# A change to a kernel

A Trainium2 kernel in raw Bass. Each change is traced through the code before it is run; then its result is given, and at the end why.

## The inputs

From the reference program:

~~~python
D_MODEL = 1024
BATCH = 1
SEQ = 1024
DEPTH = 1
D_MIX = D_MODEL
C_CONV = D_MIX // 4
C_POOL = D_MIX // 4
C_ATTN = D_MIX - C_CONV - C_POOL
DIFF_HEADS = 4
DIFF_HEAD_DIM = C_ATTN // (2 * DIFF_HEADS)
CONV_WIDTH = 31
POOL_WINDOWS = (2, 4, 8, 16)
POOL_GROUP = C_POOL // len(POOL_WINDOWS)
N_IN = 2 * C_CONV + C_POOL + 3 * C_ATTN
N_EXPERT_GROUPS = 4
EXPERTS_PER_GROUP = 4
N_EXPERTS = N_EXPERT_GROUPS * EXPERTS_PER_GROUP
D_EXPERT = D_MODEL // 4
MOE_TOP_K = 2
ATTN_BLOCK = 128
NORM_EPS = 1e-6
DEPTH_2 = 2
PLE_DIM = 256
EPS = 1e-6
MLA_HEADS = 4
MLA_Q_RANK = 384
MLA_KV_RANK = 256
MLA_NOPE = 128
MLA_ROPE = 64
MLA_V = 128
MLA_WIDTH = MLA_HEADS * MLA_V
ROPE_THETA = 10000.0
Q_BLOCK = 128
GLA_HEADS = 4
GLA_DK = 64
GLA_DV = 128
GLA_WIDTH = GLA_HEADS * GLA_DV
GLA_GATE_RANK = 16
GLA_TAU = 16.0
GLA_CHUNK = 64
D_MIX_2 = MLA_WIDTH + GLA_WIDTH
D_IN = sum(IN_SPLITS)
_drawn_inputs = setup_inputs
def setup_inputs(seed=0):
    out = dict(first_inputs(seed))
    for name, value in second_inputs(seed + 1).items():
        if name != "x":
            out[name + "_2"] = value
    return out
def setup_inputs(seed=0):
    import zlib
    import numpy as np
    out = dict(_drawn_inputs(seed))
    spreads = {}
    factors = {'conv_b': 3.333,
     'conv_ln_g': 4.686,
     'conv_ln_b': 5.549,
     'conv_pw_b': 3.004,
     'pool_scale': 4.021,
     'q_norm_g': 4.034,
     'k_norm_g': 3.552,
     'attn_sub_norm_g': 2.822,
     'router_g_b': 7.978,
     'router_e_b': 8.0,
     'ln_mix_2': 3.304,
     'mla_q_norm_2': 8.0,
     'mla_kv_norm_2': 8.0,
     'gla_b_gate_fwd_2': 4.463,
     'gla_b_gate_bwd_2': 4.271,
     'gla_out_norm_2': 6.697,
     'ple_norm_2': 8.0,
     'final_norm_2': 2.791}
    for name, (base, spread) in spreads.items():
        noise = np.random.default_rng([zlib.crc32(name.encode()), seed]).standard_normal(out[name].shape)
        drawn = base * np.exp(spread * noise) if base else spread * noise
        out[name] = __import__('jax').numpy.asarray(drawn.astype(out[name].dtype))
    for name, factor in factors.items():
        out[name] = (out[name] * factor).astype(out[name].dtype)
    return out
~~~

## The kernel

This version passes the check below. Parts that the changes do not touch are left out, as marked.

~~~python
from contextlib import ExitStack
import numpy as np
import concourse.bass as bass
from concourse import mybir
F32 = mybir.dt.float32
F32R = mybir.dt.float32r
I32 = mybir.dt.int32
U32 = mybir.dt.uint32
ALU = mybir.AluOpType
ACT = mybir.ActivationFunctionType
AX = mybir.AxisListType
ds = bass.ds
P = 128
S = 1024
D = 1024
NT = S // P
KD = D // P
HALF = 512
# ... lines 19 to 32 left out
C_CQ, C_CKV, C_KR, C_GA, C_GQ, C_GK, C_GV, C_LR, C_GG = 0, 384, 640, 704, 1216, 1472, 1728, 2240, 2272
# ... lines 34 to 37 left out
V_AG, V_FG, V_CB, V_LG, V_LB, V_PB, V_PS, V_QG, V_KG, V_SG, V_CW = 0, 8, 16, 18, 20, 22, 24, 26, 27, 28, 29
NV1 = V_CW + 2 * TAPS
L_MIX, L_PLE, L_QN, L_KVN, L_GB, L_GO = 0, 8, 16, 19, 21, 25
# ... lines 41 to 57 left out
class Chain:
    def __init__(self, eng, semaphore, base=0):
        self.eng, self.semaphore, self.base, self.n = eng, semaphore, base, 0
    def link(self, ins):
        self.n += 1
        ins.then_inc(self.semaphore, 1)
        self.eng.wait_ge(self.semaphore, self.base + self.n)
def settle(eng, semaphore):
    eng.sem_inc(semaphore, 1)
def accumulate(pe, o, pairs):
    last = len(pairs) - 1
    for i, (l, r) in enumerate(pairs):
        mm = pe.matmul(o, l, r, start=(i == 0), stop=(i == last))
    return mm
def accumulate_split(pe, o, parts, before=None):
    last = len(parts) - 1
    for i, (lh, ll, rh, rl) in enumerate(parts):
# ... lines 75 to 78 left out
        mm = pe.matmul(o, ll, rh, start=False, stop=(i == last))
    return mm
def program(nc, A, out):
    ctx = ExitStack()
    with ctx:
        def sb(name, shape, dt=F32):
            return ctx.enter_context(nc.sbuf_tensor(name, shape, dt))
        def sem(name):
            return ctx.enter_context(nc.semaphore(name))
        def sems(name, n):
            return [sem(f"{name}{i}") for i in range(n)]
# ... lines 90 to 92 left out
        MIX = sb("MIX", [P, KD, S])
        WF = sb("WF", [P, 4, KD, P])
        WT = sb("WT", [P, 2, KD, HALF])
        X = sb("X", [P, 10240])
        xn = sb("xn", [P, 2, D])
# ... lines 98 to 102 left out
        X_at = big + 3 * row + 4 * 4 * KD * P + 4 * 2 * KD * HALF
        WF_at, WT_at = big + 3 * row, big + 3 * row + 4 * 4 * KD * P
# ... lines 105 to 109 left out
        wu_hi = nc.alloc_sbuf_tensor_at("WU_hi", [P, 2, KD, P], F32R, offset=X_at + 4 * 9 * S)
        Hr = nc.alloc_sbuf_tensor_at("H_lo", [P, NT, KD, P], F32R, offset=big)
        cq_hi = nc.alloc_sbuf_tensor_at("CQ_hi", [P, 3, S], F32R, offset=WT_at)
        cq_lo = nc.alloc_sbuf_tensor_at("CQ_lo", [P, 3, S], F32R, offset=X_at)
        uq_hi = [nc.alloc_sbuf_tensor_at("UQa_hi", [P, 3, 2 * P], F32R, offset=WF_at + 4 * 3328),
                 nc.alloc_sbuf_tensor_at("UQb_hi", [P, 3, 2 * P], F32R, offset=X_at + 4 * 5 * S)]
        uq_lo = [nc.alloc_sbuf_tensor_at("UQa_lo", [P, 3, 2 * P], F32R, offset=WF_at + 4 * 2048),
                 nc.alloc_sbuf_tensor_at("UQb_lo", [P, 3, 2 * P], F32R, offset=WF_at)]
        PTr = [nc.alloc_sbuf_tensor_at("PTa", [P, 2, KD, 2 * P], F32R, offset=WT_at + 4 * 4 * S),
               nc.alloc_sbuf_tensor_at("PTb", [P, 2, KD, 2 * P], F32R, offset=X_at + 4 * 6 * S)]
        w1_hi = [(nc.alloc_sbuf_tensor_at("W1a_hi", [P, 4, HALF], F32R, offset=X_at + 4 * 8 * S),
# ... lines 121 to 126 stand in the diff
        vec2 = sb("vec2", [P, LAYERS + 1, NV2])
        vl = sb("vl", [P, NV2])
        kc = sb("kc", [P, NK])
        eps = sb("eps", [P, 1])
        mhalf = sb("mhalf", [P, 8])
        ss = sb("ss", [P, 8])
        rs = sb("rs", [P, 8])
        stat = sb("stat", [P, 64])
# ... lines 135 to 141 stand in the diff
        ps = ctx.enter_context(nc.psum_tensor("ps", [P, 8, HALF], F32))
        psf = ps[:, :, :].rearrange("p b n -> p (b n)")
        def bank(b, n=HALF, at=0):
            return ps[:, b, at:at + n]
        def quads(b):
            return ps[:, b, :].rearrange("p (c n) -> p c n", n=P)
# ... lines 148 to 154 left out
        WTf = WT[:, :, :, :].rearrange("p s k n -> p (s k n)")
        WFf = WF[:, :, :, :].rearrange("p s k n -> p (s k n)")
        def slot(flat, i, n=1):
            return flat[:, i * S:(i + n) * S]
# ... lines 159 to 229 left out
        q_dup = [slot(X, 0), slot(X, 1)]
        k_dup = [slot(X, 2), slot(X, 3)]
        cum, la, gt, q_in, sqg = (slot(X, i) for i in range(4, 9))
        wgs = small[:, :].rearrange("p (h n) -> p h n", h=4)
        refs, lasts, decay = (marks[:, 16 * i:16 * i + 16] for i in range(3))
        k_in = slot(WTf, 0)
        q_even, q_odd = slot(WTf, 2), slot(WTf, 3)
        kv = slot(WTf, 4, 2).rearrange("p (c v) -> p c v", c=NCH)
        st = slot(WTf, 6, 2).rearrange("p (c v) -> p c v", c=NCH)
        ks, Asum, Af, Ab = (MIX[:, i, :] for i in range(4))
        kv_pairs = kv.rearrange("p (t r) v -> p t r v", r=2)
# ... lines 241 to 247 stand in the diff
        c_q = [slot(X, i) for i in range(3)]
        c_kv = [slot(X, 3), slot(X, 4)]
        kr = slot(X, 5)
        sq_q = [slot(X, 6), slot(X, 7), slot(WTf, 0)]
        sq_kv = [xn[:, 1, :], slot(X, 8)]
        r_q, r_kv = slot(WTf, 4), slot(X, 6)
# ... lines 254 to 256 left out
        rot = WTf[0:64, 3 * S:3 * S + HALF]
        p_tok = slot(WFf, 0, 2).rearrange("p (t c) -> p t c", t=NT)
        wpp = slot(WFf, 2, 2).rearrange("p (c n) -> p c n", c=2)
        pT = slot(X, 4, 2).rearrange("p (c t) -> p c t", c=2)
        sgp = slot(WFf, 0).rearrange("p (b n) -> p b n", b=2)
        fgain = rope[:, :]
        krr = slot(X, 8)
# ... lines 264 to 270 stand in the diff
                UNITS += [("gv", h, C_GV + h * P, P), ("gg", h, C_GG + h * P, P)]
        UNITS += [("cq", i, C_CQ + i * P, P) for i in range(3)] + [("ckv", i, C_CKV + i * P, P) for i in range(2)]
# ... lines 273 to 279 stand in the diff
        STEPS = 4 * NT + 2
        for g in range(STEPS):
            if g // NT + 1 < 4 and g < 4 * NT:
                FILLS.append(("p", g // NT + 1, g % NT))
# ... lines 284 to 288 left out
        const_in, ag_in, idready = sem("const_in"), sem("ag_in"), sem("idready")
        n_ss, n_rs, n_xn = sem("n_ss"), sem("n_rs"), sem("n_xn")
        n_tp, n_ht = sem("n_tp"), sem("n_ht")
        pool_chain, dve_chain, act_chain = sem("pool_chain"), sem("dve_chain"), sem("act_chain")
        b_w, b_ready, b_evac = sems("b_w", 3), sem("b_ready"), sems("b_evac", 2)
        p_ready = sem("p_ready")
        c_w, c_ready, c_evac = sems("c_w", 2), sem("c_ready"), sem("c_evac")
        c_red, c_rs, c_qn, c_tp, c_tev = (sem(n) for n in ("c_red", "c_rs", "c_qn", "c_tp", "c_tev"))
        cv_dve, pool_d = sem("cv_dve"), sem("pool_d")
        pl_ready, pl_evac = sem("pl_ready"), sem("pl_evac")
        ln_pe, ln_dve, ln_act = sem("ln_pe"), sem("ln_dve"), sem("ln_act")
        pw_ready, pw_evac = sem("pw_ready"), sem("pw_evac")
        lam_e, padded = sem("lam_e"), sem("padded")
        pw_in = sem("pw_in")
        s_ready, s_max, s_neg, e_ready, a_ready, t_ready, at_evac, o_ready, o_cp, o_n, ot_ready, ot_evac = (
            sem(n) for n in ("s_ready", "s_max", "s_neg", "e_ready", "a_ready", "t_ready", "at_evac",
                             "o_ready", "o_cp", "o_n", "ot_ready", "ot_evac"))
        wo_w, wo_ready, wo_evac = sems("wo_w", 2), sem("wo_ready"), sem("wo_evac")
        xn_st = sems("xn_st", 2)
        rw_zero, rw_in, rt_ready, rt_cp, rt_tp = (
            sem(n) for n in ("rw_zero", "rw_in", "rt_ready", "rt_cp", "rt_tp"))
        rx, rx_done, rm_ready, rp_ready, slots_set, slots_init, slots_in, experts_set = (
            sem(n) for n in ("rx", "rx_done", "rm_ready", "rp_ready", "slots_set", "slots_init", "slots_in", "experts_set"))
        iotas = sem("iotas")
        m_wgu, m_wd, m_hg, m_sc = (sems(n, 2) for n in ("m_wgu", "m_wd", "m_hg", "m_sc"))
        m_tab, m_tok, m_dst = sem("m_tab"), sem("m_tok"), sem("m_dst")
        m_xt, m_ht, m_gu, m_sg, m_act, m_at, m_aT, m_dn, m_y = (
            sem(n) for n in ("m_xt", "m_ht", "m_gu", "m_sg", "m_act", "m_at", "m_aT", "m_dn", "m_y"))
        h_in = sem("h_in")
        comb = sem("comb")
# ... lines 319 to 324 stand in the diff
        C_DONE = 2 * NT
        cqh_ready, cql_ready, uqh_ready, uql_ready, pt_hi = c_red, c_rs, c_qn, c_tp, c_tev
        u_w, u_ready, u_evac = sems("u_w", 2), sem("u_ready"), sems("u_evac", 2)
        g_pe, g_act, g_dve = sem("g_pe"), sem("g_act"), sem("g_dve")
        GLA_STEPS = {g_pe: [("z", 0)], g_act: [("t", 0), ("e", 0)], g_dve: [("d", 0), ("k", 0), ("q", 0)]}
        for h in range(4):
            more = h < 3
            GLA_STEPS[g_pe] += [("a", h), ("kt", h), ("kv", h)] + [("z", h + 1)] * more + [("o", h), ("ms", h)]
            GLA_STEPS[g_act] += [("ks", h), ("kvc", h)] + [("t", h + 1), ("e", h + 1)] * more + [("sq", h), ("r", h)]
            GLA_STEPS[g_dve] += [("am", h), ("st", h)] + [("d", h + 1), ("k", h + 1), ("q", h + 1)] * more + [("done", h)]
# ... lines 335 to 338 left out
        l_ms, l_r, l_c = sem("l_ms"), sem("l_r"), sem("l_c")
        wh_ready, wl_ready, mx_hi, mx_lo = sem("wh_ready"), sem("wl_ready"), sem("mx_hi"), sem("mx_lo")
        uw, f_ready, f_evac = sems("uw", 2), sem("f_ready"), sems("f_evac", 2)
        a_s, a_neg, a_e, a_p, a_t, a_tev = sem("a_s"), sem("a_neg"), sem("a_e"), sem("a_p"), sems("a_t", 2), sems("a_tev", 2)
        p_in, p_tp, p_ev, pg_ready, pg_sg, pg_evac = sem("p_in"), sem("p_tp"), sem("p_ev"), sem("pg_ready"), sem("pg_sg"), sem("pg_evac")
        f_out, out_st = sem("f_out"), sem("out_st")
        settled = sem("settled")
        block = ctx.enter_context(nc.Block())
        def nt_act(act, N, t, ready, stored=None, squares=None, scale=True):
            if t < NT:
                act.wait_ge(*ready(t))
                if squares is None:
                    act.wait_ge(n_tp, N * NT + (t + 1))
                elif t >= 1:
                    act.wait_ge(n_ss, N * NT + t)
                act.activation(xn[:, t % 2, :] if squares is None else squares, H[:, t, :], ACT.Square, accum_out=ss[:, t:t + 1]).then_inc(n_ss, 1)
            if t >= 1 and scale:
                act.wait_ge(n_rs, N * NT + t)
                act.wait_ge(n_tp, N * NT + t)
                if stored is not None:
                    act.wait_ge(stored[(t - 1) % 2], 16 * ((t - 1) // 2) + 16)
                act.activation(xn[:, (t - 1) % 2, :], H[:, t - 1, :], ACT.Copy, scale=rs[:, t - 1:t]).then_inc(n_xn, 1)
        def nt_pool(pool, chain, N, scale=False):
            for t in range(NT):
# ... lines 363 to 366 left out
                if scale:
                    pool.wait_ge(n_rs, N * NT + t + 1)
                    pool.wait_ge(n_tp, N * NT + t + 1)
                    pool.tensor_scalar(xn[:, t % 2, :], H[:, t, :], rs[:, t:t + 1], None, ALU.mult).then_inc(n_xn, 1)
# ... lines 371 to 376 left out
        def nt_dve(dve, N, t, gain, to=HT):
# ... lines 378 to 449 left out
        def unit_evac(L, u, half):
            return L * NU + (u + 2)
# ... lines 452 to 459 left out
        def _(sp):
# ... lines 461 to 466 left out
            for u in range(6):
                c, kind = u // 3, u % 3
# ... lines 469 to 530 left out
            def load_gu(i, o):
                e, p = expert(i, o), o % 2
                wait_past(sp, m_gu, i * 2 + (o - 1))
                sp.dma_start(WT[:, p, :, 0:DE], A["w_gate"][0, ds(e, 1)].rearrange("a (k p) c -> p (a k) c", p=P)).then_inc(m_wgu[p], 16)
                sp.dma_start(WT[:, p, :, DE:2 * DE], A["w_up"][0, ds(e, 1)].rearrange("a (k p) c -> p (a k) c", p=P)).then_inc(m_wgu[p], 16)
            def load_d(i, o):
                e, p = expert(i, o), o % 2
                wait_past(sp, m_dn, i * 2 + (o - 1))
                sp.dma_start(wd[:, p, :, :], A["w_down"][0, ds(e, 1)].rearrange("a (k p) c -> p (a k) c", p=P)).then_inc(m_wd[p], 16)
# ... lines 540 to 556 left out
            def layer(L):
                win = A["w_in_2"][ds(L, 1)].rearrange("a (k p) c -> p (a k) c", p=P)
                def up_weights(h):
# ... lines 560 to 564 left out
                    sp.dma_start(ukv[s], A["w_ukv_2"][ds(L, 1), :, h * 256:h * 256 + 256].rearrange("a (k p) c -> p (a k) c", p=P)).then_inc(uw[s], 16)
                for u, (kind, i, c0, n) in enumerate(UNITS):
                    if u >= 2:
                        sp.wait_ge(u_ready, L * 2 * NU + 2 * (u - 1))
                        settle(sp, settled)
                    if u == 1:
                        for t in range(NT):
                            sp.wait_ge(h_in, L * NT + (t + 1))
                            settle(sp, settled)
                            sp.dma_start(h_dram[t * P:(t + 1) * P, :], H[:, t, :]).then_inc(h_st[2 * t // NT], 16)
                        sp.wait_ge(h_in, L * NT + NT)
                        settle(sp, settled)
# ... lines 577 to 591 stand in the diff
                    sp.wait_ge(f_ready, L * NF + FI[("p", h - 2, 7)] + 1)
                    up_weights(h)
                sp.wait_ge(f_ready, L * NF + FI[("p", 3, 7)] + 1)
                sp.dma_start(WT[:, 0, :, :], A["w_out_2"][ds(L, 1), :, 0:HALF].rearrange("a (k p) c -> p (a k) c", p=P)).then_inc(wo_w[0], 16)
                sp.wait_ge(f_ready, L * NF + FI[("v", 14, 0)] + 1)
                sp.dma_start(WT[:, 1, :, :], A["w_out_2"][ds(L, 1), :, HALF:D].rearrange("a (k p) c -> p (a k) c", p=P)).then_inc(wo_w[1], 16)
# ... lines 598 to 600 left out
                settle(sp, settled)
# ... lines 602 to 605 left out
                sp.dma_start(p_tok, A["p_2"][ds(L, 1), 0].rearrange("a (t p) c -> p (a t) c", p=P)).then_inc(p_in, 16)
                sp.dma_start(wpp, A["w_ple_proj_2"][ds(L, 1)].rearrange("a (k p) c -> p (a k) c", p=P)).then_inc(p_in, 16)
# ... lines 608 to 612 left out
            sp.dma_start(fgain, A["final_norm_2"].rearrange("(a d) -> a d", a=1).to_broadcast([P, D])).then_inc(row_in, 16)
# ... lines 614 to 618 left out
        def _(pool):
            chain = Chain(pool, pool_chain)
            chain.link(pool.memset(ident[:, :], 0.0))
            pool.affine_select(out=ident[:, :], in_=ident[:, :], pattern=[[-1, P]], compare_op=ALU.not_equal, fill=1.0,
                               base=0, channel_multiplier=1).then_inc(idready, 1)
            pool.memset(ones[:, :], 1.0).then_inc(idready, 1)
# ... lines 625 to 629 left out
            pool.affine_select(out=shared[:, 0:S], in_=shared[:, 0:S], pattern=[[-1, S]], compare_op=ALU.is_ge, fill=NEG,
                               base=S - P, channel_multiplier=1).then_inc(idready, 1)
# ... lines 632 to 640 left out
            for c in range(2):
# ... lines 642 to 649 left out
                for lo, ww in ((0, wA), (64, wB)):
# ... lines 651 to 655 left out
                    last = pool.tensor_tensor(pp[r, 2 * PADP:W0], ww[r, 2 * PADP:W0], pp[r, 2 * PADP:W0], ALU.subtract)
# ... lines 657 to 701 left out
            base = chain.n
            def gather(i, o):
# ... lines 704 to 706 left out
                pool.tensor_copy(tok_of[:, p, 0:1], tabs[:, ds(i * 2 + o, 1), 0:1].rearrange("p a c -> p (a c)")).then_inc(m_tok, 1)
# ... lines 708 to 713 left out
            def scatter(i, o):
# ... lines 715 to 717 left out
                pool.tensor_copy(dst_of[:, p, 0:1], tabs[:, ds(i * 2 + o, 1), 1:2].rearrange("p a c -> p (a c)")).then_inc(m_dst, 1)
# ... lines 719 to 728 left out
            for o in range(3):
                gather(0, o)
            experts(pool, expert_pool)
            pool.wait_ge(v2_in, 16 * 14)
# ... lines 733 to 739 stand in the diff
                    w, n = 1 - u % 2, UNITS[u][3]
                    pool.wait_ge(uh_ready, L * NU + (u + 1))
                    settle(pool, settled)
                    pool.tensor_tensor(WFr[:, w, :, 0:n], WF[:, w, :, 0:n], wu_hi[:, w, :, 0:n].bitcast(F32), ALU.subtract).then_inc(ul_ready, 1)
# ... lines 744 to 756 stand in the diff
                pool.wait_ge(*gla(L, "kt", 3))
                pool.wait_ge(ul_ready, L * NU + 16)
                settle(pool, settled)
                pool.tensor_copy(kr[64:P, :], kr0).then_inc(z_ready, 1)
                pool.wait_ge(z_ready, L * 5 + 3)
# ... lines 762 to 776 stand in the diff
            with nc.allow_non_contiguous_dma(reason="a gain, one value a partition"):
                act.dma_start(vec1[:, V_AG:V_AG + 8], A["attn_norm_g"][0].rearrange("(c p) -> p c", p=P)).then_inc(ag_in, 16)
            for t in range(NT):
                nt_act(act, 0, t, lambda t: (x_in[t], 16), squares=psf[:, 6 * HALF:8 * HALF], scale=False)
# ... lines 781 to 790 left out
            for c in range(2):
# ... lines 792 to 799 left out
                for half in range(2):
                    n = 6 * c + 4 + half
                    act.wait_ge(b_ready, n + 1)
                    act.activation(p_pad[:, c, PADP + half * HALF:PADP + (half + 1) * HALF], bank(n % 2), ACT.Copy).then_inc(b_evac[n % 2], 1)
                    if c == 0:
                        b_hi(act, 3 + half)
            act.drain().then_inc(p_ready, 4)
            act.wait_ge(lam_e, 1)
            act.activation(lam4[:, 2:4], lam4[:, 0:2], ACT.Exp).then_inc(lam_e, 1)
            for n in range(3 * NT):
                act.wait_ge(c_ready, n + 1)
                if n < 2 * NT:
# ... lines 812 to 815 left out
                    act.activation(xn[:, n % 2, 0:HALF], bank(n % 2), ACT.Square).then_inc(c_evac, 1)
                else:
                    act.activation(V1[:, n - 2 * NT, :], bank(n % 2), ACT.Copy).then_inc(c_evac, 1)
# ... lines 819 to 891 left out
            def expert_act(i, o):
                t = i * 2 + o
                if has(i, o - 1):
# ... lines 895 to 897 left out
                    act.activation(actT[:, p, :, :], quads(4)[:, 0:2, :], ACT.Copy).then_inc(m_aT, 1)
# ... lines 899 to 902 left out
                if has(i, o - 1):
                    act.wait_ge(m_dn, t)
                    wait_past(act, m_sc[p], i * 16 + 16 * ((o - 1) // 2))
                    act.activation(yb[:, p, :], psf[:, 6 * HALF:8 * HALF], ACT.Copy).then_inc(m_y, 1)
            experts(act, expert_act)
            for half in range(2):
                act.sem_inc(u_evac[half], 1)
                act.sem_inc(f_evac[half], 1)
            PER = 4 * 2 + 4 + 2
            def rows_hi(act, L, t):
                act.wait_ge(n_ht, ht_ready(L * 2 + 2, t + 1))
                ts = slice(t * P, (t + 1) * P)
                act.activation(HTr[:, :, ts], MIX[:, :, ts], ACT.Copy).then_inc(mx_hi, 1)
# ... lines 916 to 919 left out
            def layer(L):
                hc = Chain(act, act_chain, L * PER)
                def unit_hi(u):
                    w, n = 1 - u % 2, UNITS[u][3]
                    act.wait_ge(u_w[u % 2], L * 16 * W_LAYER[u % 2] + 16 * W_SOFAR[u])
                    act.activation(wu_hi[:, w, :, 0:n], WF[:, w, :, 0:n], ACT.Copy).then_inc(uh_ready, 1)
                act.wait_ge(vl_ready, L + 1)
                act.wait_ge(n_tp, L * 2 * NT + (3 * NT + 1))
# ... lines 928 to 932 left out
                def evac(kind, i, between=None):
                    u = UI[(kind, i)]
                    for half in range(2):
                        hs = slice(half * HALF, (half + 1) * HALF)
                        act.wait_ge(u_ready, L * 2 * NU + 2 * u + half + 1)
# ... lines 938 to 945 stand in the diff
                            dup, scale = (q_dup, 64 ** -0.5) if kind == "gq" else (k_dup, 1.0)
                            for h in range(2):
                                for r in range(2):
                                    o = act.activation(dup[h][64 * r:64 * r + 64, hs], ps[64 * h:64 * h + 64, half, :], ACT.Copy, scale=scale)
                        if kind == "gv":
                            o = act.activation(gv[i % 2][:, hs], bank(half), ACT.Copy)
                        if kind == "gg":
                            o = act.activation(MIX[:, 4 + i, hs], bank(half), ACT.Silu)
                        if kind == "ga":
                            o = act.activation(MIX[:, i, hs], bank(half), ACT.Silu)
                        if kind in ("cq", "ckv"):
                            if (kind, i) == ("cq", 0):
                                act.wait_ge(*gla(L, "q", 3))
                            if (kind, i) == ("ckv", 0):
                                act.wait_ge(hz_ready, L + 1)
                            if (kind, i) == ("ckv", 1):
                                act.wait_ge(*gla(L, "done", 3))
# ... lines 963 to 969 stand in the diff
                            between()
                    if kind == "gv":
                        for half in range(2):
                            act.wait_ge(v_tp, L * 8 + (2 * i + half + 1))
                            act.activation(gv[i % 2][:, half * HALF:(half + 1) * HALF], bank(half), ACT.Copy).then_inc(v_ev, 1)
                def gate(h):
# ... lines 976 to 978 left out
                    for half in range(2):
                        hs, bias = slice(half * HALF, (half + 1) * HALF), vl[:, L_GB + h:L_GB + h + 1]
# ... lines 981 to 984 left out
                    act.activation(gt, gt, ACT.Ln, bias=ones[:, 0:1]).then_inc(g_act, 1)
# ... lines 986 to 1014 left out
                def inv_rms(to, b, width, done):
                    for half in range(2):
                        o = act.activation(to[:, half * HALF:(half + 1) * HALF], bank(b + half), ACT.Ln, scale=1.0 / width, bias=eps[:, 0:1])
                    hc.link(o)
                    act.activation(to, to, ACT.Exp, scale=-0.5).then_inc(done, 1)
# ... lines 1020 to 1036 left out
                    if h < 3:
                        exps(h + 1)
                    square(h)
                    evac(*under[h][2], between=lambda: rms(h))
                evac("ckv", 1)
# ... lines 1042 to 1049 stand in the diff
                def up_hi(h):
                    act.wait_ge(uw[h % 2], L * 128 + 64 * (h // 2) + 64)
                    act.activation(uq_hi[h % 2][:, :, :], uq[h % 2], ACT.Copy).then_inc(uqh_ready, 1)
# ... lines 1053 to 1058 stand in the diff
                    kind, h, j = FILLS[f]
                    if kind != "p" or j in (2, 3):
                        return
                    act.wait_ge(f_ready, L * NF + f + 1)
                    to = HTr[:, 4 * (h % 2) + (0, 0, None, None, 2, 2, 3, 3)[j], (j % 2) * HALF:(j % 2 + 1) * HALF]
                    act.activation(to, bank(f % 2), ACT.Copy).then_inc(fh_ready, 1)
                def weights_hi(i, k):
# ... lines 1066 to 1068 left out
                    act.activation(w_hi[n][:, k, :], WT[:, n, k, :], ACT.Copy).then_inc(wh_ready, 1)
                def mix_hi(t):
                    ts = slice(t * P, (t + 1) * P)
                    act.activation(HTr[:, :, ts], MIX[:, :, ts], ACT.Copy).then_inc(mx_hi, 1)
# ... lines 1073 to 1078 left out
                for g in range(STEPS):
# ... lines 1080 to 1090 left out
                    if 1 <= g <= 4 * NT:
                        q = g - 1
                        G = q // 2
                        if G >= 2 and q % 2 == 0:
                            act.wait_ge(f_ready, L * NF + FI[("v", G - 2, 0)] + 1)
                        for i in range(2):
                            act.wait_ge(a_t[i], L * 4 * NT + q + 1)
                            act.activation(PTr[G % 2][:, 0, 4 * i:4 * i + 4, (q % 2) * P:(q % 2 + 1) * P], quads(6 + i), ACT.Copy).then_inc(pt_hi, 1)
# ... lines 1099 to 1144 left out
        def _(pe):
# ... lines 1146 to 1149 left out
            for u in range(6):
                pe.wait_ge(wl_ready, u + 1)
                for half in range(2):
                    n, hs = 2 * u + half, slice(half * HALF, (half + 1) * HALF)
# ... lines 1154 to 1201 left out
            for g in range(NB + 5):
                if g < NB:
# ... lines 1204 to 1207 left out
                    for j in range((W + HALF - 1) // HALF):
                        w = min(HALF, W - j * HALF)
                        for m in range(2):
                            r = slice(64 * m, 64 * m + 64)
                            mm = pe.matmul(bank(2 * m + j, w), qT[r, h, b * P:(b + 1) * P], kT[r, h, j * HALF:j * HALF + w], start=True, stop=True)
# ... lines 1213 to 1272 left out
            def gate_up(i, o, ks):
# ... lines 1274 to 1278 left out
                for k in ks:
                    mm = pe.matmul(bank(2 + p), hgT[:, p, k, :], WT[:, p, k, :], start=(k == 0), stop=(k == KD - 1))
# ... lines 1281 to 1288 left out
            def down(i, o):
# ... lines 1290 to 1293 left out
                for n in range(2):
                    mm = accumulate(pe, bank(6 + n), [(actT[:, p, k, :], wd[:, p, k, n * HALF:(n + 1) * HALF]) for k in range(2)])
                mm.then_inc(m_dn, 1)
# ... lines 1297 to 1311 left out
            def layer(L):
                def unit(kind, i, between=None):
                    u = UI[(kind, i)]
                    s = u % 2
                    w = 1 - s
                    if u == 0:
                        nt_pe(pe, L * 2 + 2, NT - 1)
                    pe.wait_ge(ul_ready, L * NU + (u + 1))
                    for half in range(2):
                        if u == 0:
                            pe.wait_ge(mx_lo, mx_at(L, 0, (half + 1) * NT // 2 - 1))
                        pe.wait_ge(u_evac[half], L * NU + u + 1)
                        if u >= 1 and UNITS[u - 1][0] == "gv":
                            pe.wait_ge(v_ev, L * 8 + (2 * UNITS[u - 1][1] + half + 1))
                        m, hs = UNITS[u][3], slice(half * HALF, (half + 1) * HALF)
                        mm = accumulate_split(pe, ps[0:m, half, :].rearrange("p (t n) -> p t n", t=4),
                                                  [(wu_hi[:, w, k, 0:m], WFr[:, w, k, 0:m], HTr[:, k, hs].rearrange("p (t n) -> p t n", t=4), Hr[:, 4 * half:4 * half + 4, k, :])
                                                   for k in range(KD)])
                        mm.then_inc(u_ready, 1)
                        if half == 0 and between is not None:
                            between()
                    if kind == "gv":
                        for half in range(2):
                            pe.wait_ge(u_evac[half], unit_evac(L, u, half))
                            for t in range(4):
                                at = (4 * half + t) * P
                                tp = pe.transpose(bank(half, P, t * P), gv[i % 2][:, at:at + P], ident[:, :])
# ... lines 1339 to 1352 stand in the diff
                    if h >= 1:
                        pe.wait_ge(*gla(L, "r", h - 1))
                    for t in range(NT):
                        ts = slice(t * P, (t + 1) * P)
                        for d in range(2):
                            r = slice(64 * d, 64 * d + 64)
                            mm = pe.matmul(bank(2 + 2 * d + t // 4, P, (t % 4) * P), k_in[r, ts], q_in[r, ts], start=True, stop=True)
                    mm.then_inc(g_pe, 1)
# ... lines 1361 to 1365 left out
                def states(h):
# ... lines 1367 to 1369 left out
                    for c in range(NCH):
                        t, par = c // 2, c % 2
                        r, ts = slice(64 * par, 64 * par + 64), slice(t * P, (t + 1) * P)
                        mm = pe.matmul(bank(2 + 2 * par + t // 4, P, (t % 4) * P), ks[r, ts], gv[h % 2][r, ts], start=True, stop=True)
                    mm.then_inc(g_pe, 1)
                def outputs(h):
                    pe.wait_ge(*gla(L, "st", h))
                    for t in range(NT):
                        ts = slice(t * P, (t + 1) * P)
                        mm = accumulate(pe, bank(6 + t // 4, P, (t % 4) * P), [(gv[h % 2][:, ts], Asum[:, ts]),
                                                                             (st[:, 2 * t, :], q_even[:, ts]), (st[:, 2 * t + 1, :], q_odd[:, ts])])
                    mm.then_inc(g_pe, 1)
                def squares(h):
                    pe.wait_ge(*gla(L, "sq", h))
                    for half in range(2):
                        mm = pe.matmul(bank(4 + half), ones[:, :], sqg[:, half * HALF:(half + 1) * HALF], start=True, stop=True)
                    mm.then_inc(g_pe, 1)
# ... lines 1387 to 1390 left out
                unit("gv", 0)
                unit("gg", 0)
                under = ((("gv", 1), ("gg", 1), ("gq", 1)), (("gk", 1), ("gv", 2), ("gg", 2)), (("gv", 3), ("gg", 3), ("cq", 0)), (("cq", 1), ("cq", 2), ("ckv", 0)))
                for h in range(4):
                    inner(h)
                    unit(*under[h][0])
                    states(h)
                    if h < 3:
                        gates(h + 1)
                    unit(*under[h][1])
# ... lines 1401 to 1415 stand in the diff
                def fill(f):
                    kind, h, j = FILLS[f]
                    pe.wait_ge(f_evac[f % 2], L * (NF // 2) + f // 2 + 1)
                    o = bank(f % 2)
                    if kind == "p":
                        s, hs = h % 2, slice((j % 2) * HALF, (j % 2 + 1) * HALF)
# ... lines 1422 to 1424 left out
                        if j < 4:
                            cs = slice((j // 2) * P, (j // 2 + 1) * P)
                            mm = accumulate_split(pe, o, [(uq_hi[s][:, k, cs], uq_lo[s][:, k, cs], cq_hi[:, k, hs], cq_lo[:, k, hs]) for k in range(3)])
                        elif j < 6:
                            mm = accumulate(pe, o, [(ukv[s][:, k, 0:P], c_kv[k][:, hs]) for k in range(2)])
                        else:
                            for t in range(4):
                                ts = slice((4 * (j % 2) + t) * P, (4 * (j % 2) + t + 1) * P)
                                mm = accumulate(pe, bank(f % 2, P, t * P), [(c_kv[k][:, ts], ukv[s][:, k, P:2 * P]) for k in range(2)])
                    else:
                        G = h
# ... lines 1436 to 1442 left out
                        mm = accumulate_split(pe, bank(f % 2, 2 * P), [(HTr[:, s + 3, k * P:(k + 1) * P], Hlo[:, s + 1, k * P:(k + 1) * P], PTr[G % 2][:, 0, k, :], PTr[G % 2][:, 1, k, :])
                                                                       for k in range(KD)])
                    mm.then_inc(f_ready, 1)
# ... lines 1446 to 1451 left out
                for g in range(STEPS):
                    if g < 4 * NT:
# ... lines 1454 to 1460 left out
                        for half in range(2):
                            hs = slice(half * HALF, (half + 1) * HALF)
# ... lines 1463 to 1468 left out
                            mm = pe.matmul(o, HTr[:, s + 1, qs], kr_lo[:, hs], start=False, stop=True)
# ... lines 1470 to 1525 left out
        def _(dve):
# ... lines 1527 to 1577 left out
            for n in range(2 * NT + 2):
# ... lines 1579 to 1597 left out
                if n >= 2:
                    q = n - 2
                    dve.wait_ge(c_tp, q + 1)
                    to, gc = (qT, V_QG) if q < NT else (kT, V_KG)
# ... lines 1602 to 1604 left out
            for half in range(2):
                hs = slice(half * HALF, (half + 1) * HALF)
# ... lines 1607 to 1610 left out
            for half in range(2):
                hs = slice(half * HALF, (half + 1) * HALF)
# ... lines 1613 to 1786 left out
            base = chain.n
            PER = 166
            def layer(L):
                hc = Chain(dve, dve_chain, L * (PER or 0) + base)
# ... lines 1791 to 1819 left out
                def products(h):
                    dve.wait_ge(*gla(L, "e", h))
                    dve.wait_ge(z_ready, L * 5 + 1)
                    for half in range(2):
                        dve.wait_ge(u_evac[half], unit_evac(L, UI[("gk", h // 2)], half))
# ... lines 1825 to 1859 left out
                def finish(h):
                    dve.wait_ge(*gla(L, "r", h))
                    for half in range(2):
                        dve.wait_ge(u_evac[half], unit_evac(L, UI[("gg", h)], half))
                    for half in range(2):
                        hs = slice(half * HALF, (half + 1) * HALF)
                        o = dve.tensor_tensor(sqg[:, hs], bank(6 + half), sqg[:, hs], ALU.mult)
                    hc.link(o)
                    dve.scalar_tensor_tensor(out=MIX[:, 4 + h, :], in0=sqg, scalar=vl[:, L_GO:L_GO + 1], in1=MIX[:, 4 + h, :], op0=ALU.mult, op1=ALU.mult).then_inc(g_dve, 1)
                def rotate(to, src, hs, tmp):
                    dve.tensor_tensor(tmp, src[64:P, :], rope[64:P, hs], ALU.mult)
# ... lines 1871 to 1877 stand in the diff
                for h in range(4):
                    causal(h)
                    scan_states(h)
                    if h < 3:
# ... lines 1882 to 1884 left out
                for j, (lat, g0, r) in enumerate(((c_q, L_QN, r_q), (c_kv, L_KVN, r_kv))):
                    dve.wait_ge(l_r, L * 2 + j + 1)
# ... lines 1887 to 1889 left out
                for i in range(3):
                    dve.wait_ge(cqh_ready, C_DONE + L * 3 + i + 1)
                    dve.tensor_tensor(cq_lo[:, i, :], c_q[i], cq_hi[:, i, :].bitcast(F32), ALU.subtract).then_inc(cql_ready, 1)
                def fill(f):
                    kind, h, j = FILLS[f]
                    dve.wait_ge(f_ready, L * NF + f + 1)
                    s, hs = 4 * (h % 2), slice((j % 2) * HALF, (j % 2 + 1) * HALF)
                    if kind == "p" and j not in (2, 3):
                        hi, lo = ((0, 0), None, (2, 2), (3, 1))[j // 2]
                        dve.wait_ge(fh_ready, fill_hi(L, h, j))
                        dve.tensor_tensor(Hlo[:, s + lo, hs], bank(f % 2), HTr[:, s + hi, hs].bitcast(F32), ALU.subtract).then_inc(f_evac[f % 2], 1)
# ... lines 1901 to 1909 left out
                    else:
                        mm = MIX[:, h // 4, (h % 4) * 2 * P:(h % 4 + 1) * 2 * P]
                        o = dve.tensor_tensor(mm, bank(f % 2, 2 * P), mm, ALU.mult)
                    o.then_inc(f_evac[f % 2], 1)
                def weights_lo(i, k):
                    n = i % 2
                    dve.wait_ge(wh_ready, L * 4 * KD + W_1 + (i * KD + k + 1))
                    dve.tensor_tensor(WTr[:, n, k, :], WT[:, n, k, :], w_hi[n][:, k, :].bitcast(F32), ALU.subtract).then_inc(wl_ready, 1)
                def mix_lo(j, t):
                    dve.wait_ge(mx_hi, mx_at(L, 1 + j, t))
                    ts = slice(t * P, (t + 1) * P)
                    dve.tensor_tensor(MIXr[:, :, ts], MIX[:, :, ts], HTr[:, :, ts].bitcast(F32), ALU.subtract).then_inc(mx_lo, 1)
                dve.wait_ge(z_ready, L * 5 + 4)
                dve.tensor_tensor(kr_lo, kr, kr_hi.bitcast(F32), ALU.subtract).then_inc(z_ready, 1)
# ... lines 1924 to 1926 left out
                for g in range(STEPS):
# ... lines 1928 to 1942 left out
                    if 1 <= g <= 4 * NT:
                        q = g - 1
                        G = q // 2
                        for i in range(2):
                            to = PTr[G % 2][:, :, 4 * i:4 * i + 4, (q % 2) * P:(q % 2 + 1) * P]
# ... lines 1948 to 2000 left out
def kernel(**inputs):
# ... lines 2002 to 2004 left out
    arrays, A = {}, {}
    for name, a in list(inputs.items()) + [("kc", shape_constants())]:
        a = np.ascontiguousarray(a)
        arrays["in_" + name] = a
        A[name] = nc.dram_tensor("in_" + name, a.shape, mybir.dt.from_np(a.dtype), kind="ExternalInput").ap()
# ... lines 2010 to 2012 left out
~~~

## The check

Each version is built for the chip and then run in the instruction-level simulator with its race detector on. The run must end, and the outputs must be finite and agree with the reference within bounds. A version can fail by a data race, a semaphore race, a deadlock, NaN or inf, wrong values, a read of memory that it has not written, or a refusal by the build. The simulator fills memory that was never written with NaN and refuses most reads of bytes that still belong to an earlier tile.

## Change 1, to the kernel above

~~~diff
--- before.py
+++ after.py
@@ -121,6 +121,8 @@
                   nc.alloc_sbuf_tensor_at("W1d_hi", [P, 4, HALF], F32R, offset=X_at)), None]
         w1_hi[1] = (nc.alloc_sbuf_tensor_at("W1b_hi", [P, 6, HALF], F32R, offset=WF_at + 4 * KD * P),
                     nc.alloc_sbuf_tensor_at("W1c_hi", [P, 2, HALF], F32R, offset=X_at + 4 * 5 * S))
+        lr_rows = nc.alloc_sbuf_tensor_at("LR", [P, S], F32R, offset=WT_at + 4 * S)
+        wg_hi_tmp = nc.alloc_sbuf_tensor_at("WG_hi", [P, HALF], F32R, offset=X_at + 4 * 4 * S)
         ident = sb("ident", [P, P])
         ones = sb("ones", [P, P])
         vec1 = sb("vec1", [P, NV1])
@@ -135,7 +137,10 @@
         rope_w = sb("rope", [P, S + PADP])
         rope = rope_w[:, 0:S]
         shared = sb("shared", [P, 1280])
+        small_at = -(-nc.sbuf_base // 32) * 32
         small = sb("small", [P, 512])
+        assert nc.sbuf_base == small_at + 4 * 512
+        wg_rows = nc.alloc_sbuf_tensor_at("WG", [P, 4, P], F32R, offset=small_at)
         lamt = small[:, 0:4 * DH].rearrange("p (i d) -> p i d", i=4)
         pwb = small[:, 256:512].rearrange("p (c n) -> p c n", c=2)
         marks = sb("marks", [P, 48])
@@ -241,7 +246,6 @@
         Hlo = Hr[:, :, :, :].rearrange("p t k n -> p t (k n)")
         kr_hi, kr_lo = Hlo[:, 3, :], Hlo[:, 7, :]
         gv = [slot(WFf, 2), slot(WFf, 3)]
-        lrz = xn[:, 1, :]
         reset = shared[:, 0:S]
         mask_f, mask_b = shared[:, S:S + P], shared[:, S + P:S + 2 * P]
         y_tok = [[slot(X, t) for t in range(NT)], [slot(WTf, t) for t in range(NT)]]
@@ -264,7 +268,7 @@
         kr0 = xn[64:P, 1, :]
         pos_i = X[:, 7 * S:8 * S].bitcast(I32)
         ang, turns = slot(X, 8), slot(X, 9)
-        UNITS = [("kl", 0, C_KR, 96)]
+        UNITS = [("kl", 0, C_KR, P)]
         for pair in range(2):
             UNITS += [("gq", pair, C_GQ + pair * P, P), ("gk", pair, C_GK + pair * P, P)]
             for h in (2 * pair, 2 * pair + 1):
@@ -273,7 +277,7 @@
         UNITS += [("ga", i, C_GA + i * P, P) for i in range(4)]
         NU = len(UNITS)
         UI = {(k, i): u for u, (k, i, _, _) in enumerate(UNITS)}
-        W_DMAS = [2 if k == "kl" else 1 for k, _, _, _ in UNITS]
+        W_DMAS = [3 if k == "kl" else 1 for k, _, _, _ in UNITS]
         W_SOFAR = [sum(W_DMAS[v] for v in range(u % 2, u + 1, 2)) for u in range(NU)]
         W_LAYER = [sum(W_DMAS[s::2]) for s in range(2)]
         FILLS = [("p", 0, j) for j in range(8)]
@@ -319,6 +323,7 @@
         v2_in, vl_ready, row_in, rope_set = (
             sem(n) for n in ("v2_in", "vl_ready", "row_in", "rope_set"))
         z_ready, lz_ready, hz_ready, wg_in, kr_done = (sem(n) for n in ("z_ready", "lz_ready", "hz_ready", "wg_in", "kr_done"))
+        lr_hi, sq_sum = sem("lr_hi"), sem("sq_sum")
         uh_ready, ul_ready = sem("uh_ready"), sem("ul_ready")
         v_tp, v_ev = sem("v_tp"), sem("v_ev")
         h_st, fh_ready = sems("h_st", 2), sem("fh_ready")
@@ -577,15 +582,16 @@
                     if (kind, i) == ("ga", 0):
                         up_weights(0)
                     if kind == "kl":
-                        for to, c, m in ((0, C_KR, 64), (64, C_LR, 32)):
+                        for to, c, m in ((0, C_KR, 64), (64, C_LR, 32), (96, C_LR, 32)):
                             sp.dma_start(WF[:, 1 - u % 2, :, to:to + m], win[:, :, c:c + m]).then_inc(u_w[u % 2], 16)
                     else:
                         sp.dma_start(WF[:, 1 - u % 2, :, 0:n], win[:, :, c0:c0 + n]).then_inc(u_w[u % 2], 16)
                     if u == 1:
                         sp.wait_ge(z_ready, L * 5 + 1)
-                        for r, name in ((0, "gla_w_gate_fwd_2"), (1, "gla_w_gate_bwd_2")):
-                            sp.dma_start(wgs[16 * r:16 * r + 16, :, 64 * r:64 * r + 64],
-                                         A[name][ds(L, 1)].rearrange("a r (h d) -> r (a h) d", h=4)).then_inc(wg_in, 16)
+                        for to in (32, 64, 96):
+                            for r, name in ((0, "gla_w_gate_fwd_2"), (1, "gla_w_gate_bwd_2")):
+                                sp.dma_start(wgs[to + 16 * r:to + 16 * r + 16, :, 64 * r:64 * r + 64],
+                                             A[name][ds(L, 1)].rearrange("a r (h d) -> r (a h) d", h=4)).then_inc(wg_in, 16)
                 sp.wait_ge(u_ready, L * 2 * NU + 2 * NU)
                 up_weights(1)
                 for h in (2, 3):
@@ -733,7 +739,7 @@
             nt_pool(pool, chain, 2)
             base = chain.n
             def layer(L):
-                hc = Chain(pool, pool_chain, L * 2 * NT + base)
+                hc = Chain(pool, pool_chain, L * (2 * NT + 3) + base)
                 pool.wait_ge(h_in, L * NT + NT)
                 pool.tensor_copy(vl[:, :], vec2[:, ds(L, 1), :].rearrange("p a n -> p (a n)")).then_inc(vl_ready, 1)
                 def unit_lo(u):
@@ -744,13 +750,19 @@
                 unit_lo(0)
                 pool.memset(wgs, 0.0)
                 pool.memset(WT[:, 0, 4:KD, :], 0.0).then_inc(z_ready, 1)
-                pool.wait_ge(n_tp, L * 2 * NT + (3 * NT + 2))
-                settle(pool, settled)
-                pool.memset(lrz[0:64, :], 0.0).then_inc(lz_ready, 1)
+                pool.memset(slot(WTf, 1)[0:32, :], 0.0).then_inc(lz_ready, 1)
                 unit_lo(1)
                 pool.wait_ge(mx_lo, mx_at(L, 0, NT - 1))
                 settle(pool, settled)
                 pool.memset(MIX[:, 2:4, :], 0.0).then_inc(z_ready, 1)
+                pool.wait_ge(wg_in, L * 96 + 96)
+                settle(pool, settled)
+                hc.link(pool.tensor_copy(wg_rows[0:96, :, :], wgs[0:96, :, :]))
+                settle(pool, settled)
+                hc.link(pool.tensor_copy(wg_hi_tmp[96:P, :], small[96:P, :]))
+                settle(pool, settled)
+                hc.link(pool.tensor_tensor(wg_rows[96:P, :, :].rearrange("p h n -> p (h n)"), small[96:P, :], wg_hi_tmp[96:P, :].bitcast(F32), ALU.subtract))
+                pool.sem_inc(lz_ready, 1)
                 for u in range(2, 16):
                     unit_lo(u)
                 pool.wait_ge(kr_done, L + 1)
@@ -762,15 +774,26 @@
                 settle(pool, settled)
                 pool.tensor_copy(kr[0:64, :], kr0).then_inc(hz_ready, 1)
                 pool.wait_ge(hz_ready, L + 1)
+                def add_squares(to, more, i):
+                    for half in range(2):
+                        pool.wait_ge(u_evac[half], unit_evac(L, UI[("cq", i)] if i < 3 else UI[("ckv", 1)], half))
+                    if i == 2:
+                        pool.wait_ge(sq_sum, L * 3 + 1)
+                    settle(pool, settled)
+                    pool.tensor_tensor(to, to, more, ALU.add).then_inc(sq_sum, 1)
                 for u in range(16, NU):
                     unit_lo(u)
+                    if u < 18:
+                        add_squares(sq_q[0], sq_q[u - 15], u - 15)
+                    if u == 19:
+                        add_squares(sq_kv[0], sq_kv[1], 3)
                 for h in range(4):
                     pool.wait_ge(uqh_ready, C_DONE + L * 4 + h + 1)
                     settle(pool, settled)
                     pool.tensor_tensor(uq_lo[h % 2][:, :, :], uq[h % 2], uq_hi[h % 2][:, :, :].bitcast(F32), ALU.subtract).then_inc(uql_ready, 1)
                 nt_pool(pool, hc, L * 2 + 3)
                 nt_pool(pool, hc, L * 2 + 4)
-                assert hc.n == 2 * NT
+                assert hc.n == 2 * NT + 3
             layers(pool, layer)
         @block.scalar
         def _(act):
@@ -938,8 +961,8 @@
                         if kind == "kl":
                             for to, at, m in ((0, 0, 64), (64, 32, 32), (96, 0, 32)):
                                 act.activation(krr[to:to + m, hs], ps[at:at + m, half, :], ACT.Copy)
-                            act.wait_ge(lz_ready, L + 1)
-                            o = act.activation(lrz[0:32, hs], ps[64:96, half, :], ACT.Copy)
+                            act.wait_ge(lz_ready, L * 2 + 1)
+                            act.activation(lr_rows[64:P, hs], ps[64:P, half, :], ACT.Copy).then_inc(lr_hi, 1)
                         if kind in ("gq", "gk"):
                             if i == 1:
                                 act.wait_ge(*gla(L, "q", 1))
@@ -963,7 +986,8 @@
                             to, sq = (c_q, sq_q) if kind == "cq" else (c_kv, sq_kv)
                             act.activation(to[i][:, hs], bank(half), ACT.Copy)
                             o = act.activation(sq[i][:, hs], bank(half), ACT.Square)
-                        o.then_inc(u_evac[half], 1)
+                        if kind != "kl":
+                            o.then_inc(u_evac[half], 1)
                         if 1 <= u < NU - 1 and half == 0:
                             unit_hi(u + 1)
                         if half == 0 and between is not None:
@@ -1042,8 +1066,6 @@
                 act.wait_ge(l_ms, L * 2 + 1)
                 inv_rms(r_q, 2, 384, l_r)
                 evac("ga", 0)
-                act.wait_ge(l_ms, L * 2 + 2)
-                inv_rms(r_kv, 6, 256, l_r)
                 def latent_hi(i):
                     act.wait_ge(l_c, L * 2 + 1)
                     act.activation(cq_hi[:, i, :], c_q[i], ACT.Copy).then_inc(cqh_ready, 1)
@@ -1053,6 +1075,9 @@
                 up_hi(0)
                 for i in range(1, 4):
                     evac("ga", i, between=lambda: latent_hi(i - 1))
+                    if i == 1:
+                        act.wait_ge(l_ms, L * 2 + 2)
+                        inv_rms(r_kv, 6, 256, l_r)
                 act.activation(kr_hi, kr, ACT.Copy).then_inc(z_ready, 1)
                 assert hc.n == PER, hc.n
                 def fill(f):
@@ -1339,14 +1364,14 @@
                             tp.then_inc(v_tp, 1)
                 def gates(h):
                     if h == 0:
-                        pe.wait_ge(wg_in, L * 32 + 32)
+                        pe.wait_ge(lz_ready, L * 2 + 2)
                         pe.wait_ge(kr_done, L + 1)
                         for half in range(2):
                             pe.wait_ge(u_evac[half], unit_evac(L, 0, half))
                     else:
                         pe.wait_ge(*gla(L, "kvc", h - 1))
                     for half in range(2):
-                        mm = pe.matmul(bank(2 + half), wgs[:, h, :], lrz[:, half * HALF:(half + 1) * HALF], start=True, stop=True)
+                        mm = pe.matmul(bank(2 + half), wg_rows[:, h, :], lr_rows[:, half * HALF:(half + 1) * HALF], start=True, stop=True)
                     mm.then_inc(g_pe, 1)
                 def inner(h):
                     pe.wait_ge(*gla(L, "k", h))
@@ -1401,15 +1426,18 @@
                     outputs(h)
                     unit(*under[h][2], between=lambda: squares(h))
                 unit("ckv", 1)
+                pe.wait_ge(sq_sum, L * 3 + 2)
                 for half in range(2):
-                    accumulate(pe, bank(2 + half), [(ones[:, :], q[:, half * HALF:(half + 1) * HALF]) for q in sq_q])
-                pe.drain().then_inc(l_ms, 1)
+                    mm = pe.matmul(bank(2 + half), ones[:, :], sq_q[0][:, half * HALF:(half + 1) * HALF], start=True, stop=True)
+                mm.then_inc(l_ms, 1)
                 unit("ga", 0)
+                unit("ga", 1)
                 pe.wait_ge(*gla(L, "done", 3))
+                pe.wait_ge(sq_sum, L * 3 + 3)
                 for half in range(2):
-                    accumulate(pe, bank(6 + half), [(ones[:, :], q[:, half * HALF:(half + 1) * HALF]) for q in sq_kv])
-                pe.drain().then_inc(l_ms, 1)
-                for i in range(1, 4):
+                    mm = pe.matmul(bank(6 + half), ones[:, :], sq_kv[0][:, half * HALF:(half + 1) * HALF], start=True, stop=True)
+                mm.then_inc(l_ms, 1)
+                for i in range(2, 4):
                     unit("ga", i)
                 for half in range(2):
                     pe.wait_ge(u_evac[half], unit_evac(L, NU - 1, half))
@@ -1871,7 +1899,9 @@
                     hc.link(dve.tensor_tensor(to, src[0:64, :], rope[0:64, hs], ALU.mult))
                     return dve.tensor_tensor(to, to, tmp, ALU.add)
                 for half in range(2):
-                    dve.wait_ge(u_evac[half], unit_evac(L, 0, half))
+                    hs = slice(half * HALF, (half + 1) * HALF)
+                    dve.wait_ge(lr_hi, L * 2 + half + 1)
+                    dve.tensor_tensor(lr_rows[32:64, hs], ps[64:96, half, :], lr_rows[64:96, hs].bitcast(F32), ALU.subtract).then_inc(u_evac[half], 1)
                 rotate(kr0, krr, slice(0, S), q_in[64:P, :]).then_inc(kr_done, 1)
                 gate(0)
                 products(0)
~~~

### Trace

1. Hunks in order.
- Adds `lr_rows` (F32R, `WT_at + 4*S`, WT slot 1) and `wg_hi_tmp` (X slot 4, the bytes of `cum`).
- Adds `wg_rows` (F32R) over `small`, with an address assert.
- Removes `lrz`.
- Unit `kl` widens from 96 to 128; `W_DMAS` goes from 2 to 3.
- Adds semaphores `lr_hi` and `sq_sum`.
- SP: a third `kl` load; six gate-weight loads on `wg_in`.
- Pool: chain stride `2*NT+3`; a memset of WT slot 1 rows 0:32 replaces the `lrz` memset and its `n_tp` wait; a hi/lo split of `wgs`; a second `lz_ready` increment; `add_squares`.
- ACT: writes `lr_rows[64:P]`; no `u_evac` for `kl`; the `r_kv` root moves after `ga` 1.
- PE: `gates` reads `wg_rows` and `lr_rows` (banks 2, 3); single sum matmuls (banks 2, 3 and 6, 7) replace the accumulations and drains.
- DVE: writes `lr_rows[32:64]` and increments `u_evac` for `kl`.

2. Counts. `kl` issues three DMAs, filling columns 0:64, 64:96 and 96:128, so all 128 columns that `unit_hi(0)` reads are written, and `W_DMAS` agrees. `wg_in` gets 3×2×16 = 96 per layer; Pool waits for 96, then 192. Pool links three more per layer, matching the stride and the assert. ACT still calls `inv_rms` once for `r_q` and once for `r_kv`. The lines that decide the `small_at` assert are printed: only `small` is allocated between them.

3. Arithmetic of the gate. PSUM rows 64:96 and 96:128 both hold the low-rank values. ACT rounds them into `lr_rows[64:P]`, and DVE puts the remainder in rows 32:64. The weights sit at rows 32, 64 and 96, forward at +0 and backward at +16. Rows 0:96 are rounded in place and rows 96:128 become the remainder. The product is hi·lo + hi·hi + lo·hi, with rows 0:32 contributing zero times zero. The values are right provided the reads are accepted.

4. Legality. The DVE subtraction has one PSUM input and one SBUF input, so the rule on two SBUF inputs in different quadrants does not apply. The Pool instructions touch SBUF only, from partitions 0 and 96. The gate matmul has two F32R operands, 128 rows and 512 columns, one bank each.

5. `u_evac` and banks 0, 1. Layer 0, half 0: ACT reads bank 0 four times, with `lr_hi` on the last; DVE waits `lr_hi >= 1`, reads bank 0 and raises `u_evac[0]` from 1 to 2. PE unit 1 waits `u + 1 = 2`. Half 1 uses `lr_hi >= 2` and bank 1; layer 1 uses 3 and 4. Can an ACT increment stand in for the DVE one? ACT's first increment needs `u_ready` from unit 1, which needs value 2 already, so it cannot. `rotate` reads `krr` after both `lr_hi` waits, and that increment sits on the ACT instruction behind the `krr` writes.

6. The removed wait `n_tp >= 3*NT+2` guarded the memset into `xn[:, 1, :]`, which is gone. `kr0` in the same slot is written by DVE after `lr_hi`, which follows `u_ready`, which follows `nt_pe(pe, L*2+2, NT-1)` in unit 0. The Trainium skill, "TensorE: Matmul & The Clock Gate", states that matmuls start and end in program order and that a transpose is a matmul, so the last transpose has finished.

7. `lz_ready`. The memset gives 1 and `sem_inc` gives 2 (3 and 4 in layer 1). The `sem_inc` is a sequencer instruction, but `hc.link` waits for the subtraction to complete before it, so PE's wait for 2 covers `wg_rows`. Nothing printed waits on the memset's increment on Pool, so its order before `sem_inc` rests on later Pool completions; a semaphore complaint is possible but not shown. The memset of slot 1 is issued directly after the existing memset of slots 2 and 3, behind `h_in`; whether that covers every earlier reader of slot 1 lies in omitted lines. DVE's first write of `cum` is also left out.

8. `add_squares`, with NU = 22: `cq` is 13 to 15, `ckv` 16 and 17, `ga` 18 to 21.
- u=16: waits `u_evac >= 16` (unit 14 evacuated), adds `sq_q[1]`; `sq_sum` becomes 1.
- u=17: waits 17 and `sq_sum >= 1`, adds `sq_q[2]`; 2.
- u=19: waits 19 (unit 17), adds `sq_kv[1]`; 3.

Is there a cycle? `unit_lo(17)` needs `unit_hi(17)` in `evac` 16, which needs only `unit_lo(16)`. PE passes `sq_sum >= 2` and gives `l_ms` 1. ACT then runs `evac("ga", 0)` and `unit_hi(19)`, Pool runs `unit_lo(19)` and the third add, and PE runs `ga` 1 and passes 3. The third increment lies behind PE's wait for 2, so it cannot meet that wait. No cycle forms.

9. Overwrites around the sums. `cq_hi[:, 0]` replaces `sq_q[2]` after `l_c`, downstream of `l_ms` 1 and so of the second add. `r_kv` replaces `sq_q[0]` after `l_ms` 2, behind the matmuls that read it. ACT's later read of banks 6 and 7 precedes `evac("ga", 3)`, for which PE waits at `unit_evac(L, NU-1, half)`. These close on printed waits.

10. Who writes each new name before its first read? `wg_rows`: rows 0:96 by the copy and rows 96:128 by the subtraction, complete. `wg_hi_tmp[96:P]`: written by the copy and read after a link. `small[96:P]` is read while it still belongs to `small`. `lr_rows`: ACT writes rows 64:128 and DVE rows 32:64. Rows 0:32 are written only by `pool.memset(slot(WTf, 1)[0:32, :], 0.0)`, which goes through tensor `WT`, not `LR`. The matmul reads `lr_rows[:, half*HALF:(half+1)*HALF]`, all 128 rows, under `LR`. The last writer of rows 0:32 is another tensor, and no instruction writes them as `LR`. The simulator refuses most reads of bytes that still belong to an earlier tile, and zero weights in those rows do not remove the read. Other printed aliases (`wu_hi`, `cq_hi`, `cq_lo`, `uq_hi`, `uq_lo`) are each written under their own name before PE reads them, so beside these this is a new pattern. How the simulator treats overlapping raw tensors, the Trainium skill does not say.

11. Weighing. Counts, arithmetic, bank order and progress close on printed lines. The `lz_ready` order of step 7 is a possible fault only. The read in step 10 happens on every schedule, at `gates(0)` of layer 0, before any of the squares code runs. The forecast is a refused read of `lr_rows[0:32]` at the first gate matmul. If the simulator treats the two names as plain shared bytes, the zeros are read and the version should pass.

Verdict before the run: it reads memory that it has not written, or goes out of bounds (chance of passing: 36 in 100).

### Result

The version read memory that it had not written, or went out of bounds.

~~~text
RuntimeError: Attempt to read data for sbuf tensor LR_72 (id: 36) accessed memory that's potentially conflicting with
  - WT (line 85, 
~~~

## Trying a fix

Step 10 found this fault: tensor `LR_72`, id 36, is `lr_rows`, and `WT`, line 85, still owns its rows 0:32. The message is cut there. Those rows need zeros written as `LR`; a rounding copy from zeroed slot 2 supplies them. Step 7's open `lz_ready` order gets a wait.

~~~diff
--- before.py
+++ after.py
@@ -751,5 +751,7 @@
                 pool.memset(wgs, 0.0)
                 pool.memset(WT[:, 0, 4:KD, :], 0.0).then_inc(z_ready, 1)
-                pool.memset(slot(WTf, 1)[0:32, :], 0.0).then_inc(lz_ready, 1)
+                pool.wait_ge(z_ready, L * 5 + 1)
+                settle(pool, settled)
+                pool.tensor_copy(lr_rows[0:32, :], slot(WTf, 2)[0:32, :]).then_inc(lz_ready, 1)
                 unit_lo(1)
                 pool.wait_ge(mx_lo, mx_at(L, 0, NT - 1))
@@ -763,4 +765,5 @@
                 settle(pool, settled)
                 hc.link(pool.tensor_tensor(wg_rows[96:P, :, :].rearrange("p h n -> p (h n)"), small[96:P, :], wg_hi_tmp[96:P, :].bitcast(F32), ALU.subtract))
+                pool.wait_ge(lz_ready, L * 2 + 1)
                 pool.sem_inc(lz_ready, 1)
                 for u in range(2, 16):
~~~

All 128 rows of `lr_rows` are then written under `LR` before `gates(0)`. `z_ready` at 1, then 6, covers the memset of slots 2 and 3, and `products(0)` can overwrite slot 2 only behind the gate matmuls. The copy adds no chain link and allocates no bytes. The added waits close no cycle. What remains is a left-out user of slot 1, or a later fault that the refused read hid. Chance of passing: 77 in 100.

The patched version passed the check.

The pass confirms that the refused read is gone. By the code the gate matmul gets the same zeros as before, so the patch changes the owner of rows 0:32 and not the data. For this read it only quiets the check. The patched version was not run on a chip. The copy adds a read of slot 2 and a Pool wait on `z_ready`. The `lz_ready` wait answers a possible fault that no run has shown, and it was not tested alone.

## Why change 1 failed

The deciding rule comes from the check's statement and the message: most reads of bytes last written under another, overlapping tensor are refused, this matmul's among them. Before the change the memset and the matmul both used `lrz`, a view of `xn`, so the owner never differed.

By the code, only the checker objects to this read (chip not run): the memset precedes the matmul through `lz_ready`, ACT's `lr_hi` and DVE's `u_evac` increment.

The trace in hindsight. Step 10 decided it.

Left-out lines underlay step 6 (the body of `nt_pe`), step 7 (earlier readers of slot 1, the first write of `cum`) and step 9 (the increment of `l_c`).

The result settles step 11's doubt: the simulator tracks ownership between overlapping raw tensors. The assert held, since the version was built. The `lz_ready` order of step 7 now has a wait on Pool before the `sem_inc`. The slot 1 and `cum` overlaps of step 7 remain in the patched version. The race detector accepted them, which settles nothing about the chip.

To carry over. When a change adds a tensor with `alloc_sbuf_tensor_at` over existing bytes, list every row that each read through the new name covers. For this check, see that each such row, zero padding included, was last written through the new name and not through the tensor beneath.
